# A change to a kernel

A Trainium2 kernel in raw Bass. Each change is traced through the code before it is run; then its result is given, and at the end why.

## The inputs

From the reference program:

~~~python
D_MODEL = 1024
BATCH = 1
SEQ = 2048
DEPTH = 1
DEC_BATCH = 8
DEC_SEQ = 1
PAST_LEN = 2048
PAGE_SIZE = 128
N_HEADS = 8
QK_NOPE = 128
QK_ROPE = 64
V_DIM = 128
Q_RANK = 256
KV_RANK = 128
ATT_WIDTH = N_HEADS * V_DIM
SOFTMAX_SCALE = (QK_NOPE + QK_ROPE) ** -0.5
ROPE_BASE = 10000.0
Q_BLOCK = 128
NEG_INF = -1e30
POOL_WINDOWS = (2, 4, 8, 16)
N_POOL_GROUPS = 4
POOL_GROUP_DIM = 128
POOL_WIDTH = N_POOL_GROUPS * POOL_GROUP_DIM
POOL_HIST = 15
EPS = 1e-6
OFF_KV = Q_RANK
OFF_KR = OFF_KV + KV_RANK
OFF_ZA = OFF_KR + QK_ROPE
OFF_UP = OFF_ZA + ATT_WIDTH
OFF_ZP = OFF_UP + POOL_WIDTH
OFF_GA = OFF_ZP + POOL_WIDTH
OFF_GP = OFF_GA + D_MODEL
IN_COLS = OFF_GP + D_MODEL
SPLIT_POINTS = (OFF_KV, OFF_KR, OFF_ZA, OFF_UP, OFF_ZP, OFF_GA, OFF_GP)
kernel_name = "mla_pool_gated_hybrid_step"
_drawn_inputs = setup_inputs
def setup_inputs(seed: int = 0) -> dict:
    key = jax.random.key(seed)
    ks = jax.random.split(key, 24)
    n_pages = PAST_LEN // PAGE_SIZE
    n_used = DEC_BATCH * n_pages
    n_phys = n_used + n_used // 4
    def nrm(k, shape, scale):
        return jax.random.normal(k, shape, dtype=jnp.float32) * scale
    def gain(k, shape):
        return 1.0 + 0.05 * jax.random.normal(k, shape, dtype=jnp.float32)
    page_table = jax.random.permutation(ks[0], n_phys)[:n_used].reshape(DEC_BATCH, n_pages).astype(jnp.int32)
    return {
        "x_prompt": nrm(ks[1], (BATCH, SEQ, D_MODEL), 1.0),
        "x_sample": nrm(ks[2], (DEC_BATCH, DEC_SEQ, D_MODEL), 1.0),
        "cache_ckv": nrm(ks[3], (DEPTH, n_phys, PAGE_SIZE, KV_RANK), 1.0),
        "cache_krope": nrm(ks[4], (DEPTH, n_phys, PAGE_SIZE, QK_ROPE), 1.0),
        "state_pool": nrm(ks[5], (DEPTH, DEC_BATCH, POOL_HIST, POOL_WIDTH), 1.0),
        "page_table": page_table,
        "g_pre": gain(ks[6], (DEPTH, D_MODEL)),
        "w_in": nrm(ks[7], (DEPTH, D_MODEL, IN_COLS), D_MODEL ** -0.5),
        "g_q": gain(ks[8], (DEPTH, Q_RANK)),
        "w_uq": nrm(ks[9], (DEPTH, Q_RANK, N_HEADS * (QK_NOPE + QK_ROPE)), Q_RANK ** -0.5),
        "g_kv": gain(ks[10], (DEPTH, KV_RANK)),
        "w_uk": nrm(ks[11], (DEPTH, KV_RANK, N_HEADS, QK_NOPE), KV_RANK ** -0.5),
        "w_uv": nrm(ks[12], (DEPTH, KV_RANK, N_HEADS, V_DIM), KV_RANK ** -0.5),
        "w_o_att": nrm(ks[13], (DEPTH, ATT_WIDTH, D_MODEL), ATT_WIDTH ** -0.5),
        "w_pool": nrm(ks[14], (DEPTH, N_POOL_GROUPS, POOL_GROUP_DIM, POOL_GROUP_DIM), POOL_GROUP_DIM ** -0.5),
        "pool_scale": gain(ks[15], (DEPTH, POOL_WIDTH)),
        "w_o_pool": nrm(ks[16], (DEPTH, POOL_WIDTH, D_MODEL), POOL_WIDTH ** -0.5),
        "w_out": nrm(ks[17], (DEPTH, D_MODEL, D_MODEL), D_MODEL ** -0.5),
        "g_final": gain(ks[18], (D_MODEL,)),
    }
def setup_inputs(seed=0):
    import zlib
    import numpy as np
    out = dict(_drawn_inputs(seed))
    spreads = {}
    factors = {'cache_ckv': 5.279, 'cache_krope': 8.0, 'g_q': 8.0, 'pool_scale': 4.223}
    for name, (base, spread) in spreads.items():
        noise = np.random.default_rng([zlib.crc32(name.encode()), seed]).standard_normal(out[name].shape)
        drawn = base * np.exp(spread * noise) if base else spread * noise
        out[name] = __import__('jax').numpy.asarray(drawn.astype(out[name].dtype))
    for name, factor in factors.items():
        out[name] = (out[name] * factor).astype(out[name].dtype)
    return out
~~~

## The kernel

This version passes the check below. Parts that the changes do not touch are left out, as marked.

~~~python
import math
from contextlib import ExitStack
import numpy as np
import concourse.bass as bass
from concourse import mybir
f32 = mybir.dt.float32
f32r = mybir.dt.float32r
i32 = mybir.dt.int32
ALU = mybir.AluOpType
ACT = mybir.ActivationFunctionType
AX = mybir.AxisListType
P = 128
D = 1024
KD = D // P
SEQ = 2048
NDEC = 8
NH = 8
# ... lines 18 to 50 left out
T = 412
NC = -(-(SEQ + NDEC) // T)
TOK = NC * T
# ... lines 54 to 58 left out
HD = KD // 2
# ... lines 60 to 63 left out
PAIRS = 2 * NG + KD
# ... lines 65 to 109 left out
    parts, at = [], 0
# ... lines 111 to 135 left out
def project(nc, io, keep, block):
    with ExitStack() as ctx:
# ... lines 138 to 144 left out
        assert nc.sbuf_base == keep["rows_at"]
        wlat = sb("wlat", [P, 2, KD, LAT], f32r)
        assert nc.sbuf_base >= keep["ahead_to"]
        wq = sb("wq", [P, 2, KQ, QCOLS], f32r)
        gpre = sb("gpre", [P, KD])
# ... lines 150 to 154 left out
        wlat_f = nc.alloc_sbuf_tensor_at("a_wlat_f", [P, KD, LAT], f32, offset=keep["q_at"])
        wuk_t = nc.alloc_sbuf_tensor_at("a_wuk_t", [P, NH, R], f32, offset=keep["q_at"] + 4 * KD * LAT)
        warm = sb("warm", [P, 1])
        x = sb("x", [P, 2, D])
        xt = sb("xt", [P, 2, KD, P])
        junk = sb("junk", [P, QR + R])
        hf = sb("hf", [P, 2, KD, P])
        xt_first = sb("xt_first", [P, KD, NARROW])
        ht = sb("ht", [P, 2, 2, KD, P], f32r)
# ... lines 164 to 182 left out
        assert nc.sbuf_base <= keep["pt_at"]
# ... lines 184 to 186 left out
        FIRST, CONSTS = 16 * 3, 16 * 5
# ... lines 188 to 208 left out
        LAST_STEP, ABSORB_STEP, PIECES = NT + 3, 2, KD // 2
# ... lines 210 to 333 left out
        def _(act):
# ... lines 335 to 349 left out
            for piece in range(PIECES):
                act.wait_ge(wlat_in[piece // 2], 16)
                at = slice(2 * piece, 2 * piece + 2)
                act.activation(wlat[:, 0, at, :], wlat_f[:, at, :], ACT.Copy).then_inc(wq_hi, 1)
                if piece % 2:
                    for k in range(KQ):
                        act.wait_ge(absorbed, 2 * (piece // 2) + k + 1)
                        act.activation(wq[:, 0, k, QROPE + 512 * (piece // 2):QROPE + 512 * (piece // 2) + 512],
                                       ps_q[2 * (piece // 2) + k][:, :], ACT.Copy).then_inc(wq_hi, 1)
                if piece == 1:
                    square(1)
                if piece == 0:
# ... lines 362 to 411 left out
        def _(dve):
            def tokens(n):
# ... lines 414 to 419 left out
                for k in range(KD):
# ... lines 421 to 433 left out
            for piece in range(PIECES):
                dve.wait_ge(wq_hi, piece + 2 * (piece // 2) + 1)
                at = slice(2 * piece, 2 * piece + 2)
# ... lines 437 to 508 left out
        def _(pe):
# ... lines 510 to 523 left out
            for i in range(1, LAST_STEP + 1):
                if i <= NT:
# ... lines 526 to 528 left out
                    if n == 0:
                        for piece in range(PIECES):
                            pe.wait_ge(weights_ok, piece + 1)
                            mm = three_products(pe, ps_lat[:, 0:LAT], lambda a, k: ht[:, 0, a, 2 * piece + k, :],
                                                lambda b, k: wlat[:, b, 2 * piece + k, :], 2,
                                                first=piece == 0, last=piece == PIECES - 1)
                            if piece == PIECES - 2:
                                spread(1)
                    else:
                        mm = three_products(pe, ps_lat[:, 0:LAT], lambda a, k: ht[:, n % 2, a, k, :],
                                            lambda b, k: wlat[:, b, k, :], KD)
# ... lines 540 to 628 left out
def attend_orders():
# ... lines 630 to 635 left out
    turns = [("T", u, j) for u in range(units) for j in range(tiles(u))]
# ... lines 637 to 671 left out
                out.append(("T", u - 2, tiles(u - 2) - 1))
# ... lines 673 to 713 left out
    while any(q for e in queues for q in queues[e]):
        engine = min((e for e in queues if any(queues[e])), key=lambda e: now[e])
        ready, later = None, []
        for queue in queues[engine]:
            if queue:
# ... lines 719 to 721 left out
                at = max((done[x] + landing.get((queue[0][0], x[0]), 0.0) for x in wanted), default=-1.0) + 0.1
                if queue[0][0] == "Q":
                    at = max(at, loaded.get(queue[0][1], 0.0))
# ... lines 725 to 737 left out
def attend(nc, io, keep, early, block):
    with ExitStack() as ctx:
# ... lines 740 to 770 left out
        added, pair_io = sem("added"), [sem("pair_io0"), sem("pair_io1")]
        assert keep["rows_at"] + 16 * UNIT * 4 <= early["rn_at"]
# ... lines 773 to 775 left out
        assert nc.sbuf_base <= keep["pt_at"]
# ... lines 777 to 785 left out
        last_turn = lambda u: number["T", u, tiles(u) - 1] + 1
# ... lines 787 to 984 left out
        def _(pe):
            assert orders["PE"][0:NS] == [("S", 0, h, 0) for h in range(NS)]
# ... lines 987 to 1030 left out
def pair_tiles():
    pairs = [(("U", g), ("ZP", g)) for g in range(NG)]
    pairs += [(("ZA", 2 * j), ("ZA", 2 * j + 1)) for j in range(NH // 2)]
    return pairs + [(("GA", n), ("GP", n)) for n in range(KD)]
def last_tiles():
    return [("OA", n) for n in range(KD)] + [("OP", pair) for pair in range(KD // 2)]
# ... lines 1037 to 1050 left out
NTILE = len(TILES_LAST)
SLOTS = slot_order()
SLOT = {step: s for s, step in enumerate(SLOTS)}
FIRST = len(SLOTS)
UNITS = FIRST + 2 * NTILE * NC
# ... lines 1056 to 1067 left out
def merge_ahead(nc, ctx, keep, early):
# ... lines 1069 to 1076 left out
    def at(first, name, shape, dt=f32):
# ... lines 1078 to 1087 left out
    for n, (t_at, two_at, one_at) in enumerate(((at_t[0], upper, rotary), (at_t[1], after_t, high))):
        operands.append((at(one_at, f"hb1_{n}", [P, 2, HD, HA], f32r), at(two_at, f"hb2_{n}", [P, 2, 2, HD, HA], f32r),
                         at(t_at, f"ht{n}", [P, 4, 2, HD, HA], f32r)))
# ... lines 1091 to 1096 left out
    assert tt_at + 16 * HA + 640 <= top - 384
# ... lines 1098 to 1178 left out
    at = bass.IndirectOffsetOnAxis(ap=rows[:, sequence:sequence + 1], axis=0)
    pool.indirect_dma_start(cn[:, :, :].rearrange("p t r -> p (t r)"), None, io["cache_ckv"], at).then_inc(cache_in, 16)
def fetch_rotary(pool, io, rows, sequence, rn, cache_in):
    at = bass.IndirectOffsetOnAxis(ap=rows[:, sequence:sequence + 1], axis=0)
    pool.indirect_dma_start(rn[:, :, :].rearrange("p t r -> p (t r)"), None, io["cache_krope"],
                            at).then_inc(cache_in, 16)
def decode(nc, io, keep, early, ahead):
    with ExitStack() as ctx:
# ... lines 1187 to 1200 left out
        assert nc.sbuf_base == early["rows_end"]
# ... lines 1202 to 1206 left out
        assert nc.sbuf_base == ahead["rkeys_at"]
# ... lines 1208 to 1213 left out
        assert small + (GROUPS * P + R + GROUPS * NDEC) * 4 <= keep["kt_last"]
# ... lines 1215 to 1219 left out
        assert nc.sbuf_base <= ahead["upper_at"]
# ... lines 1221 to 1402 left out
                pe.wait_ge(pt_dve, 3 * g + 3)
                pe.wait_ge(new_in, 32)
                for s, j, to in columns(g):
                    mm = pe.matmul(ps_o[g][to, 0:R], ptn[:, g, to], cnew[:, :], start=False, stop=True)
                mm.then_inc(o_ok, 1)
            def turn_latents(g):
                pe.wait_ge(o_sb, g + 1)
                if g == 1:
                    pe.wait_ge(olat_ok, 2)
                pe.transpose(ps_ot[:, 0:P], o[:, g, :], ident[:, :]).then_inc(p_turned, 1)
            pe.wait_ge(q_ok, 1)
            for n in range(STEPS):
                for j in range(QUAD):
                    if n > 0 or j >= TURNED_AHEAD:
                        transposes(n, j)
                    if n >= 1 and j == 0:
                        scores(n - 1)
                if n == 0:
                    new_scores(0)
                    new_scores(1)
            scores(STEPS - 1)
            turn_exponents(0)
            values(0)
            turn_exponents(1)
            turn_latents(0)
            values(1)
            pe.wait_ge(h_ok, 3 * HD)
            pe.wait_ge(w_ok, 1)
            product(pe, ahead, 0).then_inc(unit_ok, 1)
            turn_latents(1)
POOLED, POOL_MM = 3, 4
# ... lines 1434 to 1440 stand in the diff
    steps = [(0, 1), (0, 2), (0, 6), (0, 5), (0, 7)]
    for g in range(1, GROUPS_C):
        steps += [(g, 1), (g - 1, 4), (g - 1, 3), (g, 2), (g, 6), (g, 5), (g, 7)]
    last = GROUPS_C - 1
    return steps + [(GROUPS_C, 1), (last, 4), (last, 3), (GROUPS_C, 2)]
JOIN = join_order()
JOIN_SLOT = {step: n for n, step in enumerate(JOIN)}
MOVED = (("w_quarters", 0), ("w_quarters", 2), ("w_moved", 1), ("w_moved", 0), ("w_moved", 2), ("w_moved", 3),
         ("w_quarters", 3))
MOVED_OF = {1: 0, 2: 1, 6: 2, 5: 3, 7: 4, 4: 5, 3: 6}
KEPT_OF = {1: 0, 2: 1, 4: 2, 5: 3, 6: 4, 7: 5, 3: 6}
NMOVED = HD * len(MOVED)
def unit_slot(c, unit):
    return FIRST + 2 * NTILE * c + unit
def tile_slot(c, j, part):
    return unit_slot(c, 2 * j + part)
def value_slot(c, step):
    if c == 0:
        return SLOT[UV_FIRST + step, 5]
    return unit_slot(c - 1, UV_AT + step)
def merge(nc, io, keep, ahead):
    with ExitStack() as ctx:
        def at(first, name, shape, dt=f32):
            return nc.alloc_sbuf_tensor_at("d_" + name, shape, dt, offset=first)
        def sem(name):
            return ctx.enter_context(nc.semaphore("d_" + name))
        bank, ident, wr = ahead["ps"], keep["ident"], ahead["wr"]
        where = ahead["at"]
        row, half_row, token_row = (-(-4 * n // 32) * 32 for n in (TA, HA, T))
        top_u = NG * (HIST + TA) * 4
        u = at(where["pool"], "u", [P, NG, HIST + TA])
# ... lines 1472 to 1478 left out
        assert pooled_at + row + half_row <= where["low_end"]
# ... lines 1480 to 1482 left out
        assert 8 * TA + row + half_row <= 4 * RUN * R
# ... lines 1484 to 1492 left out
        u3 = p1
        assert out_at + 4 * row + 3 * half_row <= where["upper"]
        cm = [at(where["gap"] + n * row, f"cm{n}", [P, TA]) for n in range(2)]
        assert where["gap"] + 2 * row <= where["cn"]
        const = where["const"]
        head = at(const, "head", [P, NG, HIST])
        hsum = at(const + 256, "hsum", [P, NG, NDEC])
        pscale = at(const + 384, "pscale", [P, NG])
        half = at(const + 416, "half", [P, 1])
        t_at, two_at, one_at = where["t"], where["two"], where["one"]
        gat = at(t_at[0], "gat", [P, 2, NH, T], f32r)
        ols = [at(two_at[0] + n * 8 * T, f"ols{n}", [P, 2, T], f32r) for n in range(2)]
        spf = [at(two_at[0] + 16 * T + n * token_row, f"spf{n}", [P, T]) for n in range(4)]
        gated = at(two_at[0] + 16 * T + 4 * token_row, "gated", [P, T])
        wuv = at(one_at[0], "wuv", [P, 2, NH, R], f32r)
        wuv_f = at(where["tt"], "wuv_f", [P, NH, R])
        rows_at = [where["hf"] + n * token_row for n in range(4)] + [one_at[1] + n * token_row for n in range(4)]
        olf = [at(rows_at[n], f"olf{n}", [P, T]) for n in (0, 1, 4, 5)]
        zsf = [at(rows_at[n], f"zsf{n}", [P, T]) for n in (2, 3, 6, 7)]
        gpf = at(where["pool"], "gpf", [P, NG, T])
        gpl = at(zsp_at, "gpl", [P, 2, NG, T], f32r)
        saf_at = [t_at[0] + 8 * NH * T + n * token_row for n in range(4)]
        saf_at += [zsp_at + 8 * NG * T] + [where["hf"] + (4 + n) * token_row for n in range(3)]
        saf = [at(first, f"saf{n}", [P, T]) for n, first in enumerate(saf_at)]
        piece, chunk_at = 4 * HALF, 8 * HALF
        wide_at = [t_at[1] + n * chunk_at for n in range(3 * HD)] + [where["scores"] + n * chunk_at for n in range(HD)]
        ws_at, free_at = where["low_end"], one_at[1]
        over_at = where["pool"] + 2 * 4 * 7 * P
        wide_at += [free_at, free_at + chunk_at, where["scores"] - 2 * chunk_at, where["scores"] - chunk_at]
        wide_at += [ws_at + n * chunk_at for n in range(5)] + [over_at + n * chunk_at for n in range(3)]
        moved = [at(first, f"moved{n}", [P, 2, HALF], f32r) for n, first in enumerate(wide_at)]
# ... lines 1524 to 1533 stand in the diff
        y1_at = after + 7168
        u2c_at, p1c_at = y1_at + 4 * D, y1_at + 4 * D + piece
        kept_at += [p1c_at + piece, p1c_at + piece + 3584]
        y0_at = p1c_at + piece + 7168
        kept = [[[at(kept_at[2 * i + a], f"kept0_{i}_{a}", [P, 7, P], f32r) for a in range(2)] for i in range(HD)],
                [[at(t_at[0] + (2 * i + a) * 3584, f"kept1_{i}_{a}", [P, 7, P], f32r) for a in range(2)]
                 for i in range(HD)]]
        y = [[at(y0_at + n * 4 * D, f"y0_{n}", [P, D]) for n in range(2)],
             [at(y1_at, "y1_0", [P, D]), at(t_at[0] + 8 * 3584, "y1_1", [P, D])]]
        assert y0_at + 8 * D <= const + 576 and t_at[0] + 8 * 3584 + 4 * D <= t_at[1]
        u2c, p1c = at(u2c_at, "u2c", [P, HALF]), at(p1c_at, "p1c", [P, HALF])
        staged_at = [where["values"], where["values"] + 4096, over_at + 3 * chunk_at]
        staged = [at(first, f"staged{n}", [P, 8, P]) for n, first in enumerate(staged_at)]
        assert staged_at[2] + 4096 <= ws_at
        y_tail = at(staged_at[0], "y_tail", [P, D])
        tail_f = at(staged_at[1], "tail_f", [P, KD, TAIL_C])
        tail = at(staged_at[1] + 256, "tail", [P, 2, KD, TAIL_C], f32r)
        stat = at(where["gap"] + 2 * piece, "stat", [P, 2, 4, 2])
        half_c = at(where["gap"] + 2 * piece + 64, "half_c", [P, 1])
        w_in, w_hi, w_ok, unit_ok = ahead["w_in"], ahead["w_hi"], ahead["w_ok"], ahead["unit_ok"]
        h_in, h_ok = ahead["h_in"], ahead["h_ok"]
        evicted, added, sig_ok, mul_ok = sem("evicted"), sem("added"), sem("sig_ok"), sem("mul_ok")
        out_out = [*keep["h_out"], *keep["q_out"]]
        OUT_BASE = (16 * ((NT + 1) // 2), 16 * (NT // 2), 16 * NT, 16 * NT)
        const_in, const_hi, const_lo = sem("const_in"), sem("const_hi"), sem("const_lo")
        win_step, sum_ok, pl_f, pl_hi, pl_ok, pm_ok = (
            sem("win_step"), sem("sum_ok"), sem("pl_f"), sem("pl_hi"), sem("pl_ok"), sem("pm_ok"))
        carried, gated_p, gp_out = sem("carried"), sem("gated_p"), keep["ckv_out"]
        GP_BASE = 16 * NT
        ol_in, zs_in = keep["q_in"][0:2], keep["o_out"]
        OL_BASE, ZS_BASE = QUERY * (PT * NGRP // 2 - 3), 16 * PT * NGRP // 2
# ... lines 1565 to 1570 left out
        ya_ok, yp_ok, m_ok = sem("ya_ok"), sem("yp_ok"), sem("m_ok")
# ... lines 1572 to 1602 left out
        moved_hi, moved_ok, MOVED_HI, MOVED_OK = const_hi, const_lo, 2, 3
        staged_in, STAGED_BASE = ol_in, OL_BASE + 16 * NC * NH // 2
        TURN_BASE = added_t + 4 * HD
        kept_hi, kept_ok, KEPT_BASE = ahead["h_hi"], h_ok, 3 * HD * NAP
        EV_BASE, ADD_BASE = len(evict_count), len(add_count)
        evict_join = {step: EV_BASE + n + 1 for n, step in enumerate(step for step in JOIN if step[1] in (1, 6, 7)
                                                                   and step[0] < GROUPS_C)}
        add_join, total = {}, ADD_BASE
        for step in JOIN:
            if step[0] == GROUPS_C:
                total += 1
                add_join[step] = total
            elif step[1] in (3, 7):
                total += 2
                add_join[step] = total
            elif step[1] in (2, 4, 5):
                total += 1
                add_join[step] = total
        H_STEP = {PAIRS * (c - 1) + 3 + 2 * i: HD * c + i for c in range(1, NAP) for i in range(HD)}
        LOAD_H = {SLOT[g - 1, 5]: q for g, q in H_STEP.items()}
        STORE_SECOND = {SLOT[g, 4] + 5: g for g in range(NG_ALL) if kind_of(g) != "U"}
        STORE_FIRST = {SLOT[g, 3] + 6: g for g in range(NG_ALL) if kind_of(g) != "U"}
        STORE_POOL = {SLOT[g + POOL_MM + 1, 1]: g for g in pool_groups}
        LOAD_OL = {value_slot(0, h - 2) + 4: (0, h) for h in range(NH)}
        LOAD_OL |= {unit_slot(c - 1, 7 + 2 * h if h < 4 else 13 + h): (c, h) for c in range(1, NC) for h in range(NH)}
        LOAD_ZS = {value_slot(0, h - 1) + 4: (0, h) for h in range(NH)}
        LOAD_ZS |= {unit_slot(c - 1, 8 + 2 * h if h < 4 else 14 + h): (c, h) for c in range(1, NC) for h in range(NH)}
        VALUE = {value_slot(c, step): (c, step) for c in range(NC) for step in range(NH + 2)}
        LOAD_GP = {SLOT[58, 1]: 0} | {unit_slot(c, 2): c for c in range(1, NC)}
        SPLIT_GP = {SLOT[60, 5]: 0} | {unit_slot(c, 5): c for c in range(1, NC)}
        LOAD_SA = {unit_slot(c, n + (1 if c else 3)): (c, n) for c in range(NC) for n in range(KD) if c or n >= 4}
        LOAD_SP = {unit_slot(c, 10 + n if n < 4 else 16 + n): (c, n) for c in range(NC) for n in range(KD)}
# ... lines 1635 to 1649 stand in the diff
        LOAD_WUV, SPLIT_WUV = SLOT[46, 5], SLOT[49, 1]
        staged_row = lambda n: staged[n % (2 if n < HD else 3)]
        pair_of = lambda g, p: g + 2 if p == 3 else g + 1
        latents = lambda rows, c, h: rows[h % (4 if c else 2)]
        block = ctx.enter_context(nc.Block())
        @block.sync
        def _(sp):
            def load_sa(c, n):
                if c or n >= 4:
                    sp.wait_ge(sa_in[n % 4], SA_BASE[n % 4] + 16 * (2 * c + n // 4))
                if c:
                    sp.wait_ge(m_out[n % 4], M_BASE[n % 4] + 16 * (2 * c - 1 + n // 4))
                sp.dma_start(saf[n][:, :], io["sa"][:, n, c * T:c * T + T]).then_inc(sa_in[n % 4], 16)
            def load_sp(c, n):
                before = 4 * c + n // 2
                wait(sp, sp_in[n % 2], 16 * before)
                wait(sp, m_ok, c * KD + n - 3)
                sp.dma_start(spf[n % 4][:, :], io["sp"][:, n, c * T:c * T + T]).then_inc(sp_in[n % 2], 16)
            def store_m(c, n):
                sp.wait_ge(m_ok, c * KD + n + 1)
                sp.wait_ge(m_out[n % 4], M_BASE[n % 4] + 16 * (2 * c + n // 4))
                sp.dma_start(io["mg"][:, n, c * T:c * T + T], saf[n][:, :]).then_inc(m_out[n % 4], 16)
            def load_moved(m):
                source, part = MOVED[m // HD]
                wait(sp, moved_ok, MOVED_OK + m - 1 if m >= 2 else 0)
                sp.dma_start(moved_f[m % 2][:, :], io[source][m % HD, part, :, :]).then_inc(moved_in[m % 2], 16)
            def load_raw(m):
                source, part = MOVED[m // HD]
                sp.dma_start(raw[m][:, :], io[source][m % HD, part, :, :]).then_inc(raw_in, 16)
            def load_staged(q, i):
                n = HD * q + i
# ... lines 1681 to 1705 left out
            for s in range(UNITS):
                sp.wait_ge(w_ok, s + 1)
                if LEAD <= s < UNITS - WS:
# ... lines 1709 to 1745 left out
                if s in LOAD_OL:
# ... lines 1747 to 1752 left out
                    if c == NC - 1 and h == 0:
# ... lines 1754 to 1785 left out
                    sp.dma_start(quarters[:, :, :], io["w_quarters"][k, :, :, :].rearrange("q p c -> p q c")
                                 ).then_inc(quarters_in, 16)
                if s in STORE_CHANGED:
                    k = STORE_CHANGED[s]
                    sp.wait_ge(t_ok, added_t + 4 * k + 4)
                    sp.dma_start(io["w_moved"][k, :, :, :].rearrange("q p c -> p q c"), changed[:, :, :]
                                 ).then_inc(changed_out, 16)
                if s in LOAD_MOVED:
                    if LOAD_MOVED[s] == 0:
                        sp.wait_ge(changed_out, H_BASE + 16 * HD)
                    load_moved(LOAD_MOVED[s])
                if s in LOAD_STAGED:
                    load_staged(0, LOAD_STAGED[s])
                if s in LOAD_RAW:
                    if LOAD_RAW[s][0] == 0:
                        sp.wait_ge(unit_ok, tile_slot(NC - 1, KD, 0))
                        sp.wait_ge(moved_ok, MOVED_OK + 18)
                    for n in LOAD_RAW[s]:
                        load_raw(RAW_ORDER[n])
            for s in sorted(s for s in STORE_M if s >= UNITS):
                store_m(*STORE_M[s])
            load_staged(1, 0)
            sp.wait_ge(unit_ok, UNITS)
            load_staged(1, 1)
            load_staged(1, 2)
            for n in range(4):
                sp.wait_ge(m_out[n], M_BASE[n] + 16 * 2 * NC)
            load_x(0)
            for n, (g, p) in enumerate(JOIN):
                sp.wait_ge(unit_ok, UNITS + n)
                if p == 1 and 2 <= g < GROUPS_C:
# ... lines 1817 to 1823 stand in the diff
                if p == 7 and g + 2 < GROUPS_C:
                    for i in range(3):
                        load_staged(g + 2, i)
                if (g, p) == (0, 7):
                    sp.wait_ge(moved_ok, MOVED_OK + NMOVED)
                    sp.dma_start(gfin[:, :], io["g_final"].partition_broadcast(P)).then_inc(const_in, 16)
                if (g, p) == (GROUPS_C - 1, 2):
                    sp.wait_ge(kept_ok, KEPT_BASE + HD * GROUPS_C)
                    sp.wait_ge(staged_in[0], STAGED_BASE + 48 * HD * GROUPS_C // 2)
                    sp.dma_start(tail_f[:, :, :], io["mg"][:, :, SEQ:SEQ + TAIL_C]).then_inc(staged_in[0], 16)
                    sp.wait_ge(x_in, 32 * (GROUPS_C - 1))
                    sp.dma_start(y_tail[0:TAIL_C, :], io["x"][SEQ:SEQ + TAIL_C, :]).then_inc(zs_in[0], 16)
            store_y(GROUPS_C - 2)
            store_y(GROUPS_C - 1)
            sp.wait_ge(y_ok, 2 * GROUPS_C + 1)
            sp.dma_start(io["y"][SEQ:SEQ + TAIL_C, :], y_tail[0:TAIL_C, :]).then_inc(y_out, 16)
            sp.wait_ge(y_out, 32 + 32 * GROUPS_C + 16)
        @block.scalar
        def _(act):
            act.dma_start(head[:, :, :], io["head"]).then_inc(const_in, 16)
            act.dma_start(hist[:, :, :], io["hist_t"]).then_inc(const_in, 16)
            act.dma_start(pscale[:, :], io["pool_scale"]).then_inc(const_in, 16)
            def second_result(g):
                to = sig if kind_of(g) != "GA" else out_slot(g, 2)
                if kind_of(g) == "GA":
                    wait_out(act, g, 2)
                elif mul_count[g, 2] > 1:
                    act.wait_ge(mul_ok, mul_count[g, 2] - 1)
                act.wait_ge(added, add_count[g, 7])
                act.activation(to[:, 0:HA], bank[A_BANK[g % 2]][:, 0:HA], ACT.Sigmoid)
                act.activation(to[:, HA:TA], c22[g % 2][:, :], ACT.Sigmoid).then_inc(sig_ok, 1)
# ... lines 1855 to 1875 left out
            def high_raw(m):
                act.wait_ge(raw_in, RAW_BASE + 16 * len(RAW_ORDER))
                act.activation(moved[m][:, 0, :], raw[m][:, :], ACT.Copy).then_inc(moved_hi, 1)
            def high_staged(q, i):
                n = HD * q + i
                if n == 1:
                    act.wait_ge(gp_lo, NC)
                if n == HD:
                    act.wait_ge(moved_ok, MOVED_OK + NMOVED)
                act.wait_ge(t_ok, TURN_BASE + 4 * n + 4)
                act.activation(kept[q % 2][i][0][:, :, :], staged_row(n)[:, 1:8, :], ACT.Copy).then_inc(kept_hi, 1)
            def squares(q):
                act.wait_ge(added, add_join[q, 3])
# ... lines 1889 to 1919 left out
                if p == 4 and g + 1 - POOLED in pool_groups:
                    n = pool_at(g + 1 - POOLED)
                    act.wait_ge(pl_f, n + 1)
                    wait(act, pm_ok, n)
                    act.activation(pool2[:, 0, :], pooled[:, :], ACT.Copy).then_inc(pl_hi, 1)
                if s in CARRY:
                    c = CARRY[s]
                    act.wait_ge(pl_f, NG * c + NG)
                    act.activation(u[:, :, 0:HIST], u[:, :, TA:HIST + TA], ACT.Copy).then_inc(carried, 1)
                if s == SPLIT_WUV:
                    act.wait_ge(const_in, 80)
                    act.activation(wuv[:, 0, :, :], wuv_f[:, :, :], ACT.Copy).then_inc(const_hi, 1)
                if s in VALUE:
                    value_step(*VALUE[s])
                if s in SPLIT_GP:
                    act.wait_ge(gp_in, GP_BASE + 16)
                    act.activation(gpl[:, 0, :, :], gpf[:, :, :], ACT.Copy).then_inc(gp_hi, 1)
            first_result(NG_ALL - 1)
            for c in range(NC):
                for j, (kind, n) in enumerate(TILES_LAST):
                    for a in range(2):
                        s = tile_slot(c, j, a)
                        act.wait_ge(unit_ok, s + 1)
                        if s + LEAD < UNITS:
                            unit_high(act, ahead, s + LEAD)
                        if s in VALUE:
                            value_step(*VALUE[s])
                        if s in SPLIT_GP:
                            act.wait_ge(gp_in, GP_BASE + 16 * SPLIT_GP[s] + 16)
                            act.activation(gpl[:, 0, :, :], gpf[:, :, :], ACT.Copy).then_inc(gp_hi, 1)
                        if s in SPLIT_MOVED:
# ... lines 1951 to 1958 stand in the diff
                    if p == 1:
                        act.wait_ge(*((added, add_join[g - 1, 7]) if g else (m_ok, NC * KD)))
                        act.activation(p1c[:, :], bank[A_BANK[g % 2]][:, :], ACT.Copy).then_inc(evicted, 1)
                    if p == 6:
                        if g:
                            act.wait_ge(added, add_join[g - 1, 3])
                        act.activation(u2c[:, :], bank[A_BANK[g % 2]][:, :], ACT.Copy).then_inc(evicted, 1)
                    if p == 7:
                        act.wait_ge(added, add_join[g, 5])
                        act.activation(p1c[:, :], bank[A_BANK[g % 2]][:, :], ACT.Copy).then_inc(evicted, 1)
                for m in JOIN_RAW.get((g, p), ()):
                    high_raw(m)
                for i in JOIN_STAGED.get((g, p), ()):
                    high_staged(pair_of(g, p), i)
                if (g, p) == (GROUPS_C - 1, 6):
                    act.wait_ge(staged_in[0], STAGED_BASE + 48 * HD * GROUPS_C // 2 + 16)
                    act.activation(tail[:, 0, :, :], tail_f[:, :, :], ACT.Copy).then_inc(kept_hi, 1)
                if p == 3:
                    squares(g)
            act.wait_ge(added, add_join[GROUPS_C, 2])
            act.wait_ge(rinv_ok, 3 * (GROUPS_C - 1))
            for part in range(2):
                n = 4 * GROUPS_C + part
                act.wait_ge(ss_ok, n - 2)
                act.activation(bank[JUNK_BANK[n % 3]][0:TAIL_C, :], y_tail[0:TAIL_C, part * HALF:part * HALF + HALF], ACT.Square,
                               accum_out=stat[0:TAIL_C, 0, part, 0:1]).then_inc(ss_ok, 1)
        @block.gpsimd
        def _(pool):
            pool.memset(half[:, :], -0.5).then_inc(win_step, 1)
            done = [1]
            def own(instruction):
# ... lines 1990 to 2061 left out
            for c in range(NC):
                for k in range(2 * c, min(2 * c + 2, HD)):
                    change(k)
                if c == NC - 1:
                    for i in range(HD):
                        staged_sums(0, i)
                if c < NC - 1:
# ... lines 2069 to 2080 left out
        def _(dve):
# ... lines 2082 to 2117 left out
            def low_moved(m):
                dve.wait_ge(moved_hi, MOVED_HI + m + 1)
                split(dve, moved[m][:, 1, :], moved_f[m % 2][:, :], moved[m][:, 0, :]).then_inc(moved_ok, 1)
            def low_raw(m):
                dve.wait_ge(moved_hi, MOVED_HI + 18 + RAW_ORDER.index(m) + 1)
                split(dve, moved[m][:, 1, :], raw[m][:, :], moved[m][:, 0, :]).then_inc(moved_ok, 1)
# ... lines 2124 to 2187 left out
                if s in VALUE:
                    value_step(*VALUE[s])
                if s - 1 in SPLIT_GP:
                    dve.wait_ge(gp_hi, 1)
                    split(dve, gpl[:, 1, :, :], gpf[:, :, :], gpl[:, 0, :, :]).then_inc(gp_lo, 1)
            for c in range(NC):
                for j, (kind, n) in enumerate(TILES_LAST):
                    for a in range(2):
                        s = tile_slot(c, j, a)
                        dve.wait_ge(unit_ok, s + 1)
                        if kind == "OA" and a == 1:
                            dve.wait_ge(sa_in[n % 4], SA_BASE[n % 4] + 16 * (2 * c + n // 4 + 1))
                            dve.tensor_tensor(saf[n][:, :], bank[LAST_BANK[n % 2]][:, 0:T], saf[n][:, :],
                                              ALU.mult).then_inc(ya_ok, 1)
                        if kind == "OP":
                            out_n = 2 * n + a
                            gate = spf[out_n % 4]
                            dve.wait_ge(sp_in[out_n % 2], 16 * (4 * c + out_n // 2 + 1))
                            dve.tensor_tensor(gate[:, :], bank[OP_BANK[a]][:, 0:T], gate[:, :], ALU.mult).then_inc(yp_ok, 1)
                        if s + LEAD < UNITS:
                            unit_low(dve, ahead, s + LEAD)
                        if kind == "OP":
                            dve.wait_ge(yp_ok, c * KD + out_n + 1)
                            dve.wait_ge(ya_ok, c * KD + out_n + 1)
                            dve.tensor_tensor(saf[out_n][:, :], saf[out_n][:, :], gate[:, :], ALU.add).then_inc(m_ok, 1)
                        if s in VALUE:
                            value_step(*VALUE[s])
                        if s in SPLIT_GP:
                            dve.wait_ge(gp_hi, SPLIT_GP[s] + 1)
                            split(dve, gpl[:, 1, :, :], gpf[:, :, :], gpl[:, 0, :, :]).then_inc(gp_lo, 1)
                        if s in SPLIT_MOVED:
# ... lines 2219 to 2226 stand in the diff
                dve.wait_ge(unit_ok, UNITS + n + 1)
                a_bank, b_bank = bank[A_BANK[g % 2]][:, :], bank[B_BANK[g % 2]][:, :]
                if g == GROUPS_C:
                    if p == 1:
                        dve.wait_ge(zs_in[0], ZS_BASE + 16 * NC * NH // 2 + 16)
                    part = slice(0, HALF) if p == 1 else slice(HALF, D)
                    dve.tensor_tensor(y_tail[0:TAIL_C, part], y_tail[0:TAIL_C, part],
                                      bank[C_BANK if p == 1 else A_BANK[0]][0:TAIL_C, :], ALU.add).then_inc(added, 1)
                elif p == 2:
                    dve.wait_ge(evicted, evict_join[g, 1])
                    dve.tensor_tensor(p1c[:, :], p1c[:, :], bank[C_BANK][:, :], ALU.add).then_inc(added, 1)
                elif p == 5:
                    dve.wait_ge(x_in, 32 * g + 32)
                    dve.wait_ge(added, add_join[g, 2])
                    dve.tensor_tensor(quarter(g, 0, 0), quarter(g, 0, 0), p1c[:, :], ALU.add).then_inc(added, 1)
                elif p == 7:
                    dve.wait_ge(evicted, evict_join[g, 7])
                    dve.tensor_tensor(p1c[:, :], p1c[:, :], b_bank, ALU.add).then_inc(added, 1)
                    dve.wait_ge(added, add_join[g, 7] - 1)
                    dve.tensor_tensor(quarter(g, 1, 1), quarter(g, 1, 1), p1c[:, :], ALU.add).then_inc(added, 1)
                elif p == 4:
                    dve.tensor_tensor(quarter(g, 1, 0), quarter(g, 1, 0), a_bank, ALU.add).then_inc(added, 1)
                elif p == 3:
                    dve.tensor_tensor(u2c[:, :], u2c[:, :], b_bank, ALU.add).then_inc(added, 1)
                    dve.wait_ge(added, add_join[g, 3] - 1)
                    dve.tensor_tensor(quarter(g, 0, 1), quarter(g, 0, 1), u2c[:, :], ALU.add).then_inc(added, 1)
                for m in JOIN_RAW.get((g, p), ()):
                    low_raw(m)
                for i in JOIN_STAGED.get((g, p), ()):
                    low_staged(pair_of(g, p), i)
                if p == 5 and g:
# ... lines 2258 to 2265 left out
        def _(pe):
# ... lines 2267 to 2304 left out
                    mm.then_inc(pm_ok, 1)
                if s in VALUE and 1 <= VALUE[s][1] <= NH:
                    value_product(0, VALUE[s][1] - 1)
            for c in range(NC):
                for j, (kind, n) in enumerate(TILES_LAST):
                    for a in range(2):
                        s = tile_slot(c, j, a)
                        pe.wait_ge(w_ok, s + 1)
                        w = wr[s % WR]
                        if kind == "OP":
                            if (c, n, a) == (0, 0, 0):
                                pe.wait_ge(added, len(add_count))
                                pe.wait_ge(sig_ok, len(sig_count))
                            if n == 0:
                                pe.wait_ge(gp_lo, c + 1)
                            wait(pe, yp_ok, c * KD + 2 * n + a - 1)
                            three_products(pe, bank[OP_BANK[a]][:, 0:T], lambda part, k: w[:, part, k, :],
                                           lambda part, k: gpl[:, part, k, :], NG).then_inc(unit_ok, 1)
                        else:
                            if n == 0:
                                pe.wait_ge(gated_lo, c * NH + (NH if a else HD))
                            if a == 0:
                                wait(pe, ya_ok, c * KD + n - 1)
                            three_products(pe, bank[LAST_BANK[n % 2]][:, 0:T], lambda part, k: w[:, part, k, :],
                                           lambda part, k: gat[:, part, HD * a + k, :], HD, first=a == 0, last=a == 1
                                           ).then_inc(unit_ok, 1)
                        if s in VALUE and 1 <= VALUE[s][1] <= NH:
                            value_product(c + 1, VALUE[s][1] - 1)
            def tail_product(out, pairs):
                for n, (k0, block_of) in enumerate(pairs):
                    mm = three_products(pe, out, lambda a, k: tail[:, a, k0 + k, :],
# ... lines 2336 to 2344 stand in the diff
                        pe.wait_ge(added, add_join[GROUPS_C - 1, 2])
                        tail_product(bank[C_BANK][0:TAIL_C, :], ((0, MOVED_OF[1]), (HD, MOVED_OF[2])))
                    else:
                        pe.wait_ge(added, add_join[GROUPS_C - 2, 4])
# ... lines 2349 to 2355 stand in the diff
                        pe.wait_ge(added, add_join[g - 2, 4])
                if p == 2 and g:
                    pe.wait_ge(added, add_join[g - 1, 2])
                if p in (6, 7):
                    pe.wait_ge(evicted, evict_join[g, 1 if p == 6 else 6])
                if p == 4:
                    pe.wait_ge(evicted, evict_join[g, 7])
                if p == 5 and g >= 2:
                    pe.wait_ge(added, add_join[g - 2, 3])
                if p == 3:
                    pe.wait_ge(added, add_join[g, 7])
                to = bank[C_BANK if p == 2 else (B_BANK if p in (5, 3) else A_BANK)[g % 2]][:, :]
                of = kept[g % 2]
                three_products(pe, to, lambda a, k: of[k][a][:, KEPT_OF[p], :],
                               lambda b, k: moved[HD * MOVED_OF[p] + k][:, b, :], HD, first=p in (1, 2, 5),
                               again=p in (6, 7, 4, 3)).then_inc(unit_ok, 1)
def finish(outs):
    y = outs["y"]
    tail = outs["u_tail"].transpose(2, 1, 0).reshape(TAIL, NG * P)
    state = np.concatenate([outs["hist_out"], tail[HIST:, None, :]], axis=1)
    return (y[None, :SEQ], y[SEQ:SEQ + NDEC, None], outs["ckv"][None, None, :SEQ], outs["krope"][None, None, :SEQ],
            tail[None, None, :HIST], outs["ckv"][None, SEQ:SEQ + NDEC, None],
            outs["krope"][None, SEQ:SEQ + NDEC, None], state[None])
def build(nc, io):
    with ExitStack() as ctx:
        def sb(name, shape, dt=f32):
            return ctx.enter_context(nc.sbuf_tensor(name, shape, dt))
        keep = {
            "from": -(-nc.sbuf_base // 32) * 32 + 4 * P,
            "ident": sb("ident", [P, P]),
            "dead": nc.sbuf_base,
# ... lines 2387 to 2411 left out
        at = keep["rows_at"] = nc.sbuf_base
# ... lines 2413 to 2420 left out
        assert at <= keep["rows_at"] + EARLY_N * RUN * R * 4 + EARLY_R * RUN * ROPE * 4
# ... lines 2422 to 2426 left out
        assert early["rn_at"] == keep["rows_at"] + EARLY_N * RUN * R * 4
# ... lines 2428 to 2433 left out
        assert early["rows_end"] <= nc.sbuf_base + HG * SEQ * 4
# ... lines 2435 to 2445 left out
OUTPUTS = {"ckv": (ROWS, R), "krope": (ROWS, ROPE), "y": (NC * T, D), "u_tail": (P, NG, TAIL),
           "hist_out": (NDEC, HIST - 1, NG * P)}
SCRATCH = {"olat": (P, NH, TOK), "w_sums": (PAIRS, 4, P, UNIT), "w_moved": (HD, 4, P, HALF), "mg": (P, KD, NC * T), "zs": (P, NH, TOKA), "sa": (P, KD, TOKA),
           "sp": (P, KD, TOKA), "gp": (P, NG, TOKA), "ht": (P, KD, ROWS), "q": (NT, P, NGRP, HG + 2, P)}
def laid_out(x_prompt, x_sample, cache_ckv, cache_krope, state_pool, page_table, g_pre, w_in, g_q, w_uq,
# ... lines 2451 to 2469 left out
    column = lambda kind, n: rows(sources[kind][:, n * P:n * P + P], KD)
# ... lines 2471 to 2497 left out
    return {
        "x": x,
        "x_t": c(x.reshape(NT, P, KD, P).transpose(0, 3, 2, 1)), "turn": turn,
        "x_t0": c(x[SEQ:SEQ + NARROW].reshape(NARROW, KD, P).transpose(2, 1, 0)),
        "w_lat": rows(w_in[:, :LAT], KD),
# ... lines 2503 to 2505 left out
        "g_pre": c(g_pre[0].reshape(KD, P).T), "g_kv": c(g_kv[0]),
# ... lines 2507 to 2539 left out
~~~

## The check

Each version is built for the chip and then run in the instruction-level simulator with its race detector on. The run must end, and the outputs must be finite and agree with the reference within bounds. A version can fail by a data race, a semaphore race, a deadlock, NaN or inf, wrong values, a read of memory that it has not written, or a refusal by the build. The simulator fills memory that was never written with NaN and refuses most reads of bytes that still belong to an earlier tile. The race detector takes semaphore waits and drains, with what follows from them, as order. Queue order serves between TensorE's matmuls and transposes, except in the row-tile case below; on another engine it does not order a compute instruction's write after an earlier compute instruction's read, whatever the distance. It also counts as data races, when nothing orders them, two engines on one PSUM bank and 32-partition quadrant, reads included; two matmuls from different row tiles of one tiling mode into one bank and quadrant; and two Pool instructions in which different Q7 cores both read or both write the same 16 partitions, the cores being counted from each operand's start partition. A wait on an engine's compute instruction covers its earlier compute instructions. Most reads of SBUF or PSUM bytes last written under another tensor's name are refused, padding included.

## Change 1, to the kernel above

~~~diff
--- before.py
+++ after.py
@@ -1434,7 +1434,7 @@
 UV_FIRST = 54
 LAST_BANK, OP_BANK, UV_BANK, JUNK_BANK = (7, 3), (4, 2), (5, 6), (5, 6, 7)
 UV_AT = 13
-RAW_ORDER = (21, 22, 23, 18, 19, 20, 24, 25, 26, 27)
+RAW_ORDER = (18, 19, 20, 21, 22, 23, 24, 25, 26, 27)
 GROUPS_C, TAIL_C = 8, 2056 - 2048
 TWO, HALF = 2 * P, D // 2
 def join_order():
@@ -1524,10 +1524,9 @@
         quarters = at(wide_at[0], "quarters", [P, 4, HALF])
         changed = at(wide_at[2], "changed", [P, 4, HALF])
         moved_f = [at(where["gap"] + n * piece, f"moved_f{n}", [P, HALF]) for n in range(2)]
-        raw_at = {m: t_at[0] + (n * piece if n < 3 else 8 * NH * T - (len(RAW_ORDER) - n) * piece)
-                  for n, m in enumerate(RAW_ORDER)}
+        raw_at = {m: t_at[0] + n * piece for n, m in enumerate(RAW_ORDER)}
         raw = {m: at(first, f"raw{m}", [P, HALF]) for m, first in raw_at.items()}
-        assert raw_at[23] + piece <= raw_at[18]
+        assert len(RAW_ORDER) * piece <= 8 * NH * T
         gfin = at(where["gap"], "gfin", [P, D])
         after = two_at[0] - 1312
         kept_at = [one_at[0], one_at[0] + 3584, where["pool"], where["pool"] + 3584, after, after + 3584]
@@ -1635,15 +1634,14 @@
         STORE_M = {unit_slot(c, 21 + n): (c, n) for c in range(NC) for n in range(KD)}
         LOAD_QUARTERS = {unit_slot(k // 2, 3 if k % 2 == 0 else 8): k for k in range(HD)}
         STORE_CHANGED = {unit_slot(k // 2, 7 if k % 2 == 0 else 12): k for k in range(HD)}
-        SPLIT_MOVED = {unit_slot(2 + m // 6, 1 + 2 * (m % 6)): m for m in range(12)}
-        SPLIT_MOVED |= {unit_slot(NC - 1, 1 + 2 * m): 12 + m for m in range(6)}
+        SPLIT_MOVED = {unit_slot(2 + m // 8, 1 + 2 * (m % 8)): m for m in range(16)}
+        SPLIT_MOVED |= {unit_slot(NC - 1, 7): 16, unit_slot(NC - 1, 9): 17}
         LOAD_MOVED = {s: m for s, m in SPLIT_MOVED.items()}
-        LOAD_STAGED = {unit_slot(NC - 1, at): i for i, at in enumerate((2, 4, 10, 12))}
-        SPLIT_STAGED = {unit_slot(NC - 1, at): i for i, at in enumerate((4, 6, 12, 14))}
+        LOAD_STAGED = {unit_slot(NC - 1, at): i for i, at in enumerate((5, 6, 12, 13))}
+        SPLIT_STAGED = {unit_slot(NC - 1, at): i for i, at in enumerate((9, 10, 14, 16))}
         LOAD_RAW = {unit_slot(NC - 1, 19 + k): (2 * k, 2 * k + 1) for k in range(5)}
-        SPLIT_RAW = {unit_slot(NC - 1, 21): (21,), unit_slot(NC - 1, 22): (22, 23), UNITS - 1: (18, 19, 20, 24)}
-        JOIN_RAW = {(0, 1): (25, 26, 27)}
-        JOIN_STAGED = {(0, 1): (0, 1), (0, 2): (2,), (0, 6): (3,)}
+        JOIN_RAW = {(0, 1): RAW_ORDER[0:5], (0, 2): RAW_ORDER[5:8], (0, 6): RAW_ORDER[8:10]}
+        JOIN_STAGED = {(0, 6): (0,), (0, 5): (1,), (0, 7): (2, 3)}
         for g in range(1, GROUPS_C - 1):
             JOIN_STAGED |= {(g - 1, 3): (0, 1), (g, 2): (2,), (g, 6): (3,)}
         CARRY = {SLOT[PAIRS * c + 10, 5]: c for c in range(NAP - 1)}
@@ -1817,7 +1815,8 @@
                     store_y(g - 2)
                 if p == 4 and 2 <= g + 1 < GROUPS_C:
                     load_x(g + 1)
-                if (g, p) == (0, 6):
+                if (g, p) == (1, 1):
+                    sp.wait_ge(added, add_join[0, 5])
                     load_x(1)
                 if p == 2 and g + 1 < GROUPS_C:
                     load_staged(g + 1, 3)
@@ -1951,8 +1950,6 @@
                             high_moved(SPLIT_MOVED[s])
                         if s in SPLIT_STAGED:
                             high_staged(0, SPLIT_STAGED[s])
-                        for m in SPLIT_RAW.get(s, ()):
-                            high_raw(m)
             for n, (g, p) in enumerate(JOIN):
                 act.wait_ge(unit_ok, UNITS + n + 1)
                 if g < GROUPS_C:
@@ -2219,8 +2216,6 @@
                             low_moved(SPLIT_MOVED[s])
                         if s in SPLIT_STAGED:
                             low_staged(0, SPLIT_STAGED[s])
-                        for m in SPLIT_RAW.get(s, ()):
-                            low_raw(m)
             for n, (g, p) in enumerate(JOIN):
                 if (g, p) == (GROUPS_C, 2):
                     scale(GROUPS_C - 1)
@@ -2336,9 +2331,11 @@
                                         lambda b, k: moved[HD * block_of + k][:, b, :], HD,
                                         first=n == 0, last=n == len(pairs) - 1)
                 mm.then_inc(unit_ok, 1)
-            pe.wait_ge(yp_ok, NC * KD)
+            pe.wait_ge(yp_ok, NC * KD - 1)
             pe.wait_ge(ya_ok, NC * KD)
             for g, p in JOIN:
+                if (g, p) == (0, 2):
+                    pe.wait_ge(yp_ok, NC * KD)
                 if g == GROUPS_C:
                     pe.wait_ge(kept_ok, KEPT_BASE + HD * GROUPS_C + 1)
                     if p == 1:
@@ -2349,7 +2346,7 @@
                         tail_product(bank[A_BANK[0]][0:TAIL_C, :], ((0, MOVED_OF[1]), (0, MOVED_OF[5]), (HD, MOVED_OF[3])))
                     continue
                 if g == 0:
-                    pe.wait_ge(moved_ok, MOVED_OK + {5: HD * MOVED_OF[5] + HD, 7: 18 + 5}.get(p, HD * MOVED_OF[p] + HD))
+                    pe.wait_ge(moved_ok, MOVED_OK + HD * MOVED_OF[p] + HD)
                 if p == 1:
                     pe.wait_ge(kept_ok, KEPT_BASE + HD * g + HD)
                     if g >= 2:
~~~

### Trace

1. Hunks in order.
- a: `RAW_ORDER` becomes 18..27 ascending; touches `raw_at`, the `moved_hi`/`moved_ok` count order.
- b: `raw_at` packed from `t_at[0]`, ten pieces; touches `gat`, `kept[1]`, `y1_1`, which share `t_at[0]`.
- c: `SPLIT_MOVED`/`LOAD_MOVED`, `LOAD_STAGED`, `SPLIT_STAGED` get new slots; `SPLIT_RAW` removed; `JOIN_RAW` and `JOIN_STAGED` for group 0 moved later.
- d: `load_x(1)` moves from (0,6) to (1,1), behind `added >= add_join[0,5]`; touches `x_in`, `y[1]`.
- e, f: the `SPLIT_RAW` calls leave ScalarE and VectorE.
- g: the TensorE `yp_ok` wait drops by one; the full wait moves to (0,2); PSUM `OP_BANK`.
- h: the group-0 `moved_ok` wait becomes `HD * MOVED_OF[p] + HD`.

2. Constants. NC = ceil(2056/412) = 5, HD = 4, HALF = 512, piece = 2048, NTILE = 12, so 24 units per chunk. `moved_ok` base is 3. JOIN begins n=0 (0,1), 1 (0,2), 2 (0,6), 3 (0,5), 4 (0,7), 5 (1,1), 6 (0,4), 7 (0,3), 8 (1,2), 9 (1,6). TensorE step n raises `unit_ok` to UNITS+n+1; ScalarE and VectorE wait for that value, the sync queue for UNITS+n.

3. `moved_ok` counts (a, c, e, f, h). Splits now finish in the order 0..27, so the count after m is 3+m+1. TensorE needs: (0,1) 3+4, (0,2) 3+8, (0,6) 3+12, (0,5) 3+16, (0,7) 3+20, (0,4) 3+24, (0,3) 3+28. Moved 0..17 are split before the join. At n=0 raws 18..22 give 3+23; n=1 gives 23..25, 3+26; n=2 gives 26, 27, 3+28. Is any wait circular? (0,7) at n=4 needs what n=0 produces, (0,4) needs n=1, (0,3) needs n=2. Each producer step precedes its consumer. `low_raw` waits `moved_hi >= 2+18+index+1`, which matches ascending order. `high_raw` waits for all ten loads, issued at chunk-4 units 19..23 with no dependence on the join.

4. Raw bytes (b). Raw m occupies t_at[0] + (m-18)·2048, total 20480 ≤ 8·8·412 = 26368, inside `gat`. The load waits `unit_ok >= tile_slot(4, 8, 0)`, the count after unit 15, the last OA product reading `gat`. That wait orders the loads after those reads.

5. `kept[1]` over raw. `kept1` spans t_at[0] to +28672. Group 1 rows are n = 4..7; `high_staged` at `n == HD` waits `moved_ok >= MOVED_OK + NMOVED` = 3+28. It now runs at (0,6), after `high_raw` 26, 27 in the same step; VectorE runs `low_raw` 26, 27 before `low_staged` there. The wait is satisfiable and covers every read of raw; later ScalarE writes are issued behind it.

6. `y1_1` (d). It lies at t_at[0]+28672 to +32768. Raw ends at +20480, disjoint. `saf_at[0..3]` start at +26368, 1664 bytes each (1648 rounded to 32), ending at +33024, so they overlap `y1_1`; the sync queue waits all `m_out` before the join, which covers that.

7. Group-1 staging against the sync queue. `staged_row(n)` for n=4..7 is staged 1, 2, 0, 1. Loads of 4, 5, 6 come before the join. `load_staged(1, 3)` (n=7) is issued at sync step (0,2) and reuses staged[1], which n=4 holds until `low_staged` at (0,6). Its waits are left out (lines 1681 to 1705). If it blocks until n=4 is split, does anything n=4 needs sit behind it on the queue? The split needs TensorE step 2, which needs moved 8..11 and `evicted`, and `t_ok` from Pool sums on the already loaded row. No printed sync-queue instruction behind it feeds these.

8. Loads of group 2. At (0,7) the sync queue issues n=8, 9, 10 into staged 2, 0, 1, reusing rows of n=5 (split at (0,5)), n=6 and n=7 (both now split at (0,7)). VectorE step (0,7) needs TensorE step 4, `evicted` from ScalarE, which waits `added >= add_join[0,5]`; VectorE (0,5) waits `x_in >= 32`, from `load_x(0)` before the join. `load_x(1)` is now behind these loads, but its first consumer is VectorE (1,5), n=10 onward. TensorE (1,1) waits `kept_ok >= KEPT_BASE + 8`, given by the splits at (0,7). No cycle appears.

9. Is the Pool order compatible? `high_staged` waits `t_ok >= TURN_BASE + 4n + 4`. The Pool join loop is left out; the diff does not alter it.

10. `x_in` (d). VectorE (0,5) waits `x_in >= 32`. With `load_x(1)` in flight, its increments could meet that value. The new line waits `added >= add_join[0,5]`, an increment that follows that wait, so group 1's increments come after it. `load_x(2)` is at (1,4), later in the queue, and its body is left out.

11. Slots before the join (c). Moved 0..7 at chunk 2, units 1..15; 8..15 at chunk 3; 16, 17 at chunk 4, units 7, 9. `load_moved` waits `moved_ok >= 3+m-1`, the split of m-2 that last read `moved_f[m % 2]`. Do earlier writes hit live bytes? `quarters` is at wide_at[0..1] and `changed` at wide_at[2..3]; the last use is k=3 in chunk 1, and m=0 waits `changed_out` for all four stores. Moved 6, 7 move to chunk 2 and 12..15 to chunk 3, earlier than before. Moved 0..11 lie at t_at[1], 12..15 at `where["scores"]`; the earlier holders of the bytes of 12..15 are in left-out lines. Moved 16, 17 lie at one_at[1], over `olf` 2, 3 and `zsf` 2, 3, now written at units 7 and 9 against 9 and 11 before. The value steps for chunk 4 run at chunk 3 units 13..22, well before either slot, and chunk-4 products from unit 0 wait `gated_lo`.

12. `kept_ok`/`kept_hi` order. Splits at units 9, 10, 14, 16 keep i ascending, all later than before, so reuse of `wuv` and `gpf` bytes has more preceding work. Staged 0, 1 load at units 5, 6; reloads at 12, 13 follow the splits at 9, 10. `high_staged` n=1 waits `gp_lo >= 5`, raised at chunk 4 unit 5, before unit 10.

13. PSUM (g). `yp_ok >= 39` covers the VectorE read of `OP_BANK[0]` = bank 4; the 40th read is of bank 2. TensorE (0,1) writes `A_BANK[0]` before the full wait. The Trainium skill, "PSUM — Partial Sum Buffer", states that two engines on one bank and quadrant collide, so A_BANK[0] = 2 would fail. The values of `A_BANK`, `B_BANK`, `C_BANK` are left out. The printed lines name only bank 2 as uncovered for one step, and from (0,2) the wait `yp_ok >= NC * KD` covers it. ScalarE's read at (0,1) waits `m_ok >= 40`, after both reads.

14. Weighing. Counts close in steps 3 and 5, the semaphore in step 10, and no cycle shows in steps 7 and 8. Open points rest on unseen lines: the value of A_BANK[0], the waits in `load_staged`, the earlier holders of moved 12..15. The riskiest new access is the `kept[1]` write over the repacked raw bytes, closed by `act.wait_ge(moved_ok, MOVED_OK + NMOVED)`. The forecast is a pass.

Verdict before the run: it passes the check (chance of passing: 77 in 100).

### Result

The version passed the check. It also gave the right result on a Trainium2 chip.

## Why change 1 passed

A near version failed with a semaphore race:

~~~text
SemaphoreRace: SP (I-15313) increments semaphore 245:d_x_in from 32 to 48 and is not ordered after DVE (I-22318)'s wait for it >= 32, which can be met by SP (I-15303) (incremented it to 16), SP (I-15304) (incremented it to 32) and also by SP (I-15304) (incremented it to 32) and this update: on hardware the wait may pass after either.
~~~

From that version to this one:

~~~diff
--- before.py
+++ after.py
@@ -1816,5 +1816,6 @@
                 if p == 4 and 2 <= g + 1 < GROUPS_C:
                     load_x(g + 1)
-                if (g, p) == (0, 6):
+                if (g, p) == (1, 1):
+                    sp.wait_ge(added, add_join[0, 5])
                     load_x(1)
                 if p == 2 and g + 1 < GROUPS_C:
~~~

The most fragile place is `x_in`, which the `load_x` calls share. VectorE at (0,5) runs `dve.wait_ge(x_in, 32 * g + 32)`, a wait for 32 before it adds into `quarter(0, 0, 0)`.

In the near version `load_x(1)` stood at (0,6), where the printed sync-queue wait is `unit_ok >= UNITS + 2`, which does not follow that VectorE wait. The message shows the effect. I-15313 raises `d_x_in` from 32 to 48, and the wait of I-22318 can be met by I-15303 with I-15304, or by I-15304 with I-15313. The first two are likely the DMAs of `load_x(0)`, the third likely the first of `load_x(1)`.

The rule comes from the message. The Trainium skill, "DMA: Bandwidth & Descriptors", agrees: with two DMAs in flight on one semaphore, the later one's completions can fill the count before the earlier data has landed.

This version issues `load_x(1)` at (1,1), behind `sp.wait_ge(added, add_join[0, 5])`. That count is raised by the add that follows the `x_in` wait, so only group 0's loads can make 32. There is no cycle, since group 1's rows are first read at (1,5). The move without the wait is not run.

The kernel before the change also had `load_x(1)` at (0,6) and passed. The printed lines do not show why no race was reported there. The body of `load_x` is left out, but neither diff changes it, so that body alone does not explain the difference.

The trace in hindsight. Step 10 found the deciding line: it tied the wait for 32 on `x_in` to the new wait on `add_join[0, 5]`, the risk that the near run confirms. Step 14 ranked the `kept[1]` write over raw as the riskiest access instead; no run shows that access failing.

Steps 7, 8, 9, 11 and 13 rested partly on left-out lines: the waits in `load_staged`, the Pool join loop, the earlier holders of moved 12..15 and the value of `A_BANK[0]`. The pass settles these for the check: no deadlock in staging, no unordered write to those bytes and no bank conflict at (0,1).

To carry over. When a change reschedules steps around several DMA loads that count on one semaphore, check that each later load whose increments could also meet the consumer's wait for the earlier count is issued behind a wait that follows that wait, or behind the full earlier count itself.
